# A change to a kernel

A Trainium2 kernel in Tile. Each change is traced through the code before it is run; then its result is given, and at the end why.

## The inputs

From the reference program:

~~~python
D_MODEL = 1024
BATCH = 1
SEQ = 256
DEPTH = 1
N_HEADS_A = 8
HEAD_DIM = 64
WIDTH_A = N_HEADS_A * HEAD_DIM
IDX_HEADS = 8
IDX_DIM = 64
TOPK_MAX = 256
N_HEADS_B = 8
WIDTH_B = N_HEADS_B * HEAD_DIM
N_BUCKETS = 32
MAX_DISTANCE = 128
PEER_HEADS = 8
N_KEYS = 128
N_EXPERTS = N_KEYS * N_KEYS
PEER_QDIM = 256
PEER_HALF = PEER_QDIM // 2
PEER_TOPK = 16
Q_BLOCK = 128
TOK_CHUNK = 128
EPS = 1e-6
IN_SPLIT_SIZES = (WIDTH_A, WIDTH_A, WIDTH_A,
                  IDX_HEADS * IDX_DIM, IDX_DIM, IDX_HEADS,
                  WIDTH_B, WIDTH_B, WIDTH_B,
                  D_MODEL, D_MODEL)
IN_WIDTH = 3 * WIDTH_A + IDX_HEADS * IDX_DIM + IDX_DIM + IDX_HEADS + 3 * WIDTH_B + 2 * D_MODEL
kernel_name = "hybrid_dsa_stickbreak_peer_block"
_drawn_inputs = setup_inputs
def setup_inputs(seed: int = 0) -> dict:
    key = jax.random.key(seed)
    ks = jax.random.split(key, 20)
    D = D_MODEL
    nrm = jax.random.normal
    x = nrm(ks[0], (BATCH, SEQ, D), jnp.float32)
    c = nrm(ks[1], (BATCH, D), jnp.float32)
    w_ada = nrm(ks[2], (DEPTH, D, 6 * D), jnp.float32) * (0.5 * D ** -0.5)
    b_ada = nrm(ks[3], (DEPTH, 6 * D), jnp.float32) * 0.01
    norm1_g = 1.0 + 0.05 * nrm(ks[4], (DEPTH, D), jnp.float32)
    norm2_g = 1.0 + 0.05 * nrm(ks[5], (DEPTH, D), jnp.float32)
    w_in = nrm(ks[6], (DEPTH, D, IN_WIDTH), jnp.float32) * D ** -0.5
    rel_bias = nrm(ks[7], (N_BUCKETS, N_HEADS_A), jnp.float32) * 0.5
    w_proj_a = nrm(ks[8], (DEPTH, WIDTH_A, D), jnp.float32) * WIDTH_A ** -0.5
    w_proj_b = nrm(ks[9], (DEPTH, WIDTH_B, D), jnp.float32) * WIDTH_B ** -0.5
    w_out = nrm(ks[10], (DEPTH, D, D), jnp.float32) * D ** -0.5
    peer_wq = nrm(ks[11], (DEPTH, D, PEER_HEADS * PEER_QDIM), jnp.float32) * D ** -0.5
    peer_sub_keys = nrm(ks[12], (DEPTH, PEER_HEADS, 2, N_KEYS, PEER_HALF), jnp.float32) * PEER_HALF ** -0.5
    peer_u = nrm(ks[13], (DEPTH, N_EXPERTS, D), jnp.float32) * D ** -0.5
    peer_v = nrm(ks[14], (DEPTH, N_EXPERTS, D), jnp.float32) * PEER_HEADS ** -0.5
    final_g = 1.0 + 0.05 * nrm(ks[15], (D,), jnp.float32)
    return {"x": x, "c": c, "w_ada": w_ada, "b_ada": b_ada, "norm1_g": norm1_g, "norm2_g": norm2_g,
            "w_in": w_in, "rel_bias": rel_bias, "w_proj_a": w_proj_a, "w_proj_b": w_proj_b,
            "w_out": w_out, "peer_wq": peer_wq, "peer_sub_keys": peer_sub_keys, "peer_u": peer_u,
            "peer_v": peer_v, "final_g": final_g}
def setup_inputs(seed=0):
    import zlib
    import numpy as np
    out = dict(_drawn_inputs(seed))
    spreads = {}
    factors = {'b_ada': 5.488, 'norm1_g': 4.382, 'norm2_g': 4.082, 'rel_bias': 3.143}
    for name, (base, spread) in spreads.items():
        noise = np.random.default_rng([zlib.crc32(name.encode()), seed]).standard_normal(out[name].shape)
        drawn = base * np.exp(spread * noise) if base else spread * noise
        out[name] = __import__('jax').numpy.asarray(drawn.astype(out[name].dtype))
    for name, factor in factors.items():
        out[name] = (out[name] * factor).astype(out[name].dtype)
    return out
~~~

## The kernel

This version passes the check below.

~~~python
import math
from contextlib import ExitStack
import numpy as np
import concourse.bass as bass
import concourse.tile as tile
from concourse import mybir
F32 = mybir.dt.float32
F32R = mybir.dt.float32r
F16 = mybir.dt.float16
BF = mybir.dt.bfloat16
U32 = mybir.dt.uint32
AF = mybir.ActivationFunctionType
OP = mybir.AluOpType
AX = mybir.AxisListType
PSUM = bass.MemoryType.PSUM
DRAM = bass.MemoryType.DRAM
P = 128
T = 256
D = 1024
ND = 8
EPS = 1e-6
NEG = -3.0e38
GONE = -3.3e38
MASK = -1.0e30
GS = 16384.0
N_BUCKETS = 32
IDX_SCALE = (64 ** -0.5) * (8 ** -0.5)
RAW_AHEAD = 4
SPLIT_AHEAD = 2
STASH = 46
class Stream:
    def __init__(self, nc, pools, items):
        self.nc, self.items = nc, items
        self.raw, self.hi, self.lo = pools
        self.raws, self.parts = {}, {}
        self.il = self.isp = self.ic = 0
    def load(self):
        src = self.items[self.il][1]
        t = self.raw.tile([P, D], F32, tag="raw", name="raw")
        self.nc.sync.dma_start(t, src)
        self.raws[self.il] = t
        self.il += 1
    def split(self):
        nc, i = self.nc, self.isp
        while self.il < min(len(self.items), i + RAW_AHEAD):
            self.load()
        kind, _, arg = self.items[i]
        raw = self.raws.pop(i)
        if kind == "vec":
            arg(raw)
        else:
            h = self.hi.tile([P, D], F32R, tag="h", name="wh")
            nc.scalar.activation(h, raw, AF.Copy)
            l = self.lo.tile([P, D], F32R, tag="l", name="wl")
            arg.tensor_sub(l, raw, h.bitcast(F32))
            self.parts[i] = (h, l)
        self.isp += 1
    def next(self):
        while self.items[self.ic][0] == "vec":
            if self.isp <= self.ic:
                self.split()
            self.ic += 1
        i, ahead = self.ic, 0
        while self.isp < len(self.items):
            if self.isp > i and sum(1 for k in self.parts if k > i) >= SPLIT_AHEAD:
                break
            self.split()
        self.ic += 1
        return self.parts.pop(i)
def body(tc, A, out, dbg=None):
    nc = tc.nc
    top = ExitStack()
    enter = top.enter_context
    enter(tc.manual_schedule())
    pool = lambda name, bufs, stack=enter, **k: stack(tc.tile_pool(name=name, bufs=bufs, **k))
    def tap(name, t):
        if dbg is not None and name in dbg:
            nc.sync.dma_start(dbg[name], t)
    cst = pool("cst", 1)
    ring = (pool("raw", RAW_AHEAD + 1), pool("hi", SPLIT_AHEAD + 2), pool("lo", SPLIT_AHEAD + 2))
    keep = pool("keep", 1)
    scr = pool("scr", 1, space=DRAM)
    mod = cst.tile([P, 48], F32, name="mod")
    par = cst.tile([P, 64], F32, name="par")
    def vec(j, after=None):
        def f(raw):
            nc.vector.tensor_tensor_reduce(junk, raw, cond, 1.0, par[:, j:j + 1], OP.mult, OP.add,
                                           accum_out=mod[:, j:j + 1])
            if after:
                after()
        return ("vec", A["ada"][j], f)
    V = nc.vector
    items = []
    for dt in range(ND):
        items += [vec(dt), vec(8 + dt, (lambda d: lambda: make_hn(d))(dt))]
        items += [("mat", A["w1"][dt, h], V) for h in range(2)]
    late = [vec(j) for j in range(16, 48)]
    for nm, n in (("w2", 29), ("wpa", 4), ("wpb", 4), ("wout", 8), ("wq", 16)):
        for i in range(n):
            items.append(("mat", A[nm][i], V))
            if late and (nm != "w2" or i >= 4):
                items.append(late.pop(0))
    assert not late
    n1, n2 = min(STASH - 2, 56), 36
    order, nu, nv = [], 0, 0
    while nv < 128:
        if nu < n1 or (nv == 64 and nu < 64 + n2):
            order.append(("u", nu))
            nu += 1
        elif nu <= nv:
            order.append(("u", nu))
            nu += 1
        else:
            order.append(("v", nv))
            nv += 1
            if nv > 64 and nu < 128:
                order.append(("u", nu))
                nu += 1
    k = 0
    for kind, i in order:
        first = (kind == "u" and (i < n1 or 64 <= i < 64 + n2))
        eng = nc.gpsimd if first and i % 2 == 0 else V
        items.append(("mat", A[kind][i], eng))
    S = Stream(nc, ring, items)
    ident = cst.tile([P, P], F32, name="ident")
    ones = cst.tile([P, P], F32, name="ones")
    nc.vector.memset(ones, 1.0)
    nc.gpsimd.affine_select(ident, ones, pattern=[[-1, P]], base=0, channel_multiplier=1,
                            compare_op=OP.is_equal, fill=0.0)
    low = cst.tile([P, P], F32, name="low")
    nc.gpsimd.affine_select(low, ones, pattern=[[-1, P]], base=0, channel_multiplier=1,
                            compare_op=OP.is_gt, fill=0.0)
    identb = cst.tile([P, P], BF, name="identb")
    nc.vector.tensor_copy(identb, ident)
    zb = cst.tile([P, P], BF, name="zb")
    nc.vector.memset(zb, 0.0)
    dmask = cst.tile([P, P], BF, name="dmask")
    nc.gpsimd.affine_select(dmask, zb, pattern=[[1, P]], base=0, channel_multiplier=-1,
                            compare_op=OP.is_gt, fill=MASK)
    iota = cst.tile([P, P], F32, name="iota")
    nc.gpsimd.iota(iota, pattern=[[1, P]], base=0, channel_multiplier=0, allow_small_or_imprecise_dtypes=True)
    iota16 = cst.tile([P, P], F16, name="iota16")
    nc.vector.tensor_copy(iota16, iota)
    iotab = cst.tile([P, 16], BF, name="iotab")
    nc.vector.tensor_copy(iotab, iota[:, :16])
    hh = keep.tile([P, ND, T], F32R, name="hh")
    hl = keep.tile([P, ND, T], F32R, name="hl")
    x2s = ExitStack()
    x2 = pool("x2p", 1, x2s.enter_context).tile([P, ND, T], F32, name="x2")
    mixs = ExitStack()
    mix = pool("mix", 1, mixs.enter_context)
    mw = pool("mw", 2, mixs.enter_context)
    cond = mix.tile([P, D], F32, name="cond")
    junk = mix.tile([P, D], BF, name="junk")
    nc.sync.dma_start(x2, A["xT"])
    nc.sync.dma_start(cond, A["c"].to_broadcast([P, D]))
    nc.sync.dma_start(par, A["par"])
    def rstd_of(ps, pl):
        v = pl.tile([P, T], F32, name="rv")
        nc.vector.tensor_scalar(v, ps, 1.0 / D, EPS, op0=OP.mult, op1=OP.add)
        s = pl.tile([P, T], F32, name="rs")
        nc.scalar.activation(s, v, AF.Sqrt)
        r = pl.tile([P, T], F32, name="rr")
        nc.vector.reciprocal(r, s)
        nc.vector.tensor_mul(s, r, r)
        nc.vector.scalar_tensor_tensor(v, s, -0.5, v, op0=OP.mult, op1=OP.mult)
        nc.vector.scalar_tensor_tensor(r, v, 1.5, r, op0=OP.add, op1=OP.mult)
        return r
    def three(ps, wh, wl, xh, xl, start, stop, **k):
        nc.tensor.matmul(ps, wh, xh, start=start, stop=False, **k)
        nc.tensor.matmul(ps, wh, xl, start=False, stop=False, **k)
        nc.tensor.matmul(ps, wl, xh, start=False, stop=stop, **k)
    xr = mix.tile([P, ND, T], F32, tag="b8", name="xr")
    g1 = cst.tile([P, 16], F32, name="g1")
    relb = mix.tile([N_BUCKETS, 8], F32, name="relb")
    oneh = mix.tile([N_BUCKETS, 384], F32, name="oneh")
    bias = mix.tile([P, 8, T], F32, tag="d8", name="bias")
    rscr = scr.tile([8, P, 385], F32, name="rscr")
    def make_hn(dt):
        nc.vector.scalar_tensor_tensor(g1[:, dt:dt + 1], mod[:, 8 + dt:9 + dt], 1.0, par[:, 48 + dt:49 + dt],
                                       op0=OP.add, op1=OP.mult)
        hn = mw.tile([P, T], F32, name="hn")
        nc.vector.tensor_scalar(hn, xr[:, dt], g1[:, dt:dt + 1], mod[:, dt:dt + 1], op0=OP.mult, op1=OP.add)
        nc.scalar.activation(hh[:, dt], hn, AF.Copy)
        nc.vector.tensor_sub(hl[:, dt], hn, hh[:, dt].bitcast(F32))
    p0s = ExitStack()
    p0 = pool("p0", 1, p0s.enter_context, space=PSUM)
    sq = mix.tile([P, ND, T], F32, tag="a8", name="sq")
    nc.scalar.activation(sq[:, :4], x2[:, :4], AF.Square)
    nc.scalar.activation(sq[:, 4:], x2[:, 4:], AF.Square)
    ss = p0.tile([P, 512], F32, name="ss")
    for dt in range(ND):
        nc.tensor.matmul(ss[:, :T], ones, sq[:, dt], start=dt == 0, stop=dt == ND - 1)
    rstd = rstd_of(ss[:, :T], mix)
    for dt in range(ND):
        nc.vector.tensor_mul(xr[:, dt], x2[:, dt], rstd)
    sg = mix.tile([P, D], F32, tag="r4", name="sg")
    nc.scalar.activation(sg, cond, AF.Sigmoid)
    nc.vector.tensor_mul(cond, cond, sg)
    nc.sync.dma_start(relb, A["relb"])
    nc.sync.dma_start(oneh, A["oneh"])
    relx = mix.tile([N_BUCKETS, 8, P], F32, tag="q4", name="relx")
    nc.vector.tensor_copy(relx, relb[:, :, None].to_broadcast([N_BUCKETS, 8, P]))
    for h in range(8):
        rb = p0.tile([P, 512], F32, tag=f"rb{h % 2}", name="rb")
        nc.tensor.matmul(rb[:, :384], relx[:, h], oneh, start=True, stop=True)
        rbs = mw.tile([P, 384], F32, tag="ex", name="rbs")
        nc.scalar.activation(rbs, rb[:, :384], AF.Copy)
        nc.sync.dma_start(rscr[h, :, :384], rbs)
        r = rscr[h]
        nc.sync.dma_start(bias[:, h], bass.AP(tensor=r.tensor, offset=r.offset + 127, ap=[[384, P], [1, T]]))
    p0s.close()
    p1s = ExitStack()
    p1 = pool("p1", 8, p1s.enter_context, space=PSUM)
    acc = [p1.tile([P, 512], F32, tag="a", name=f"a{i}") for i in range(8)]
    for dt in range(ND):
        for half in range(2):
            wh, wl = S.next()
            for jj in range(8):
                j = half * 8 + jj
                three(acc[j // 2][:, (j % 2) * T:(j % 2 + 1) * T], wh[:, jj * P:(jj + 1) * P],
                      wl[:, jj * P:(jj + 1) * P], hh[:, dt], hl[:, dt], dt == 0 and j % 2 == 0, dt == ND - 1,
                      skip_group_check=True)
    qi = mix.tile([P, 4, T], F32, tag="q4", name="qi")
    qa = mix.tile([P, 4, T], F32, name="qa")
    ka = mix.tile([P, 4, T], F32, name="ka")
    qb = mix.tile([P, 4, T], F32, name="qb")
    kb = mix.tile([P, 4, T], F32, name="kb")
    ki2 = mix.tile([P, T], F32, name="ki2")
    wiT = mix.tile([P, T], F32, name="wiT")
    c3 = lambda t, a: t[:, a:a + 2].rearrange("p a b -> p (a b)")
    nc.scalar.activation(ki2[:64], acc[2][:64, :T], AF.Copy)
    nc.scalar.activation(wiT[64:], acc[2][64:, :T], AF.Copy)
    nc.sync.dma_start(ki2[64:], ki2[:64])
    nc.vector.tensor_copy(c3(qi, 0), acc[0])
    nc.vector.tensor_copy(c3(qi, 2), acc[1])
    nc.scalar.activation(qa[:, 0], acc[2][:, T:], AF.Copy, scale=0.125)
    nc.scalar.activation(c3(qa, 1), acc[3], AF.Copy, scale=0.125)
    nc.scalar.activation(qa[:, 3], acc[4][:, :T], AF.Copy, scale=0.125)
    nc.vector.tensor_copy(ka[:, 0], acc[4][:, T:])
    nc.vector.tensor_copy(c3(ka, 1), acc[5])
    nc.vector.tensor_copy(ka[:, 3], acc[6][:, :T])
    nc.scalar.activation(qb[:, 0], acc[6][:, T:], AF.Copy, scale=0.125)
    nc.scalar.activation(c3(qb, 1), acc[7], AF.Copy, scale=0.125)
    p1s.close()
    tap("qi", qi)
    tap("qa", qa)
    tap("ka", ka)
    psm = pool("psm", 2, space=PSUM)
    pats = ExitStack()
    pat = pool("pat", 6, pats.enter_context, space=PSUM)
    at = lambda: pat.tile([P, 512], F32, tag="at", name="at")
    va = mix.tile([P, 2, 512], F32, name="va")
    vb = mix.tile([P, 2, 512], F32, name="vb")
    gate = [mix.tile([P, 8, T], F32, tag="b8", name="gateA"), mix.tile([P, 8, T], F32, tag="c8", name="gateB")]
    yh = [mix.tile([P, 4, T], F32R, name="yh0"), None]
    yl = [mix.tile([P, 4, T], F32R, name="yl0"), None]
    madd = [mix.tile([P, T], BF, name=f"madd{i}") for i in range(2)]
    def attention():
        wi = mix.tile([P, 2, 8], F32, name="wi")
        w = at()
        for tt in range(2):
            nc.tensor.transpose(w[:, tt * 64:tt * 64 + 64], wiT[64:, tt * P:(tt + 1) * P], ident[64:, 64:])
        nc.vector.tensor_copy(wi, w[:, :P].rearrange("p (a b) -> p a b", a=2)[:, :, :8])
        yield
        rels = {}
        for tt in (1, 0):
            n = (tt + 1) * P
            rel = mix.tile([P, 8, n], F32, tag="a8" if tt else "r4", name=f"rel{tt}")
            rels[tt] = rel
            per = 512 // n
            for h0 in range(0, 8, 2 * per):
                for e in range(2):
                    s = at()
                    r = slice(64 * e, 64 * e + 64)
                    for k in range(per):
                        nc.tensor.matmul(s[:, k * n:(k + 1) * n], qi[r, h0 // 2 + k, tt * P:(tt + 1) * P], ki2[r, :n],
                                         start=True, stop=True)
                    nc.scalar.activation(rel[:, h0 + e:h0 + 2 * per:2], s.rearrange("p (a b) -> p a b", a=per),
                                         AF.Relu)
                yield
        for tt in (1, 0):
            n = (tt + 1) * P
            rel = rels[tt]
            sc = mw.tile([P, T], F32, name="isc")[:, :n]
            nc.vector.tensor_scalar(sc, rel[:, 0], wi[:, tt, 0:1], 0.0, op0=OP.mult, op1=OP.add)
            for h in range(1, 8):
                nc.vector.scalar_tensor_tensor(sc, rel[:, h], wi[:, tt, h:h + 1], sc, op0=OP.mult, op1=OP.add)
            nc.vector.tensor_scalar(sc, sc, IDX_SCALE, None, op0=OP.mult)
            sm = mw.tile([P, T], F32, name="ism")[:, :n]
            nc.gpsimd.affine_select(sm, sc, pattern=[[-1, n]], base=tt * P, channel_multiplier=1,
                                    compare_op=OP.is_ge, fill=NEG)
            yield
            m8 = mw.tile([P, 8], F32, name="m8")
            for k in range(8):
                nc.vector.max(m8, sm)
                nc.vector.match_replace(sm, m8, sm, GONE)
                if k in (2, 5):
                    yield
            mk = mw.tile([P, T], BF, name="mk")[:, :n]
            nc.vector.tensor_scalar(mk, sm, GONE, MASK, op0=OP.not_equal, op1=OP.mult)
            nc.gpsimd.affine_select(madd[tt][:, :n], mk, pattern=[[-1, n]], base=tt * P, channel_multiplier=1,
                                    compare_op=OP.is_ge, fill=MASK)
            yield
        tap("madd", madd[1])
        units = [(tt, q) for tt in (1, 0) for q in range(2)]
        L, Pm = {}, {}
        def a1(i):
            tt, q = units[i]
            n, off = (tt + 1) * P, (1 - tt) * P
            lt = [at(), at()]
            for r in range(2):
                rr = slice(64 * r, 64 * r + 64)
                for e in range(2):
                    hp = 2 * q + e
                    nc.tensor.matmul(lt[r][:, e * T:e * T + n], qa[rr, hp, tt * P:(tt + 1) * P], ka[rr, hp, :n],
                                     start=True, stop=False)
                    nc.tensor.matmul(lt[r][:, e * T:e * T + n], identb, madd[tt][:, :n], start=False, stop=True)
            lg = mw.tile([P, 4, T], F32, tag="b4a", name="lg")
            st = mw.tile([P, 16], F32, name="st")
            for k in range(4):
                e, r = divmod(k, 2)
                nc.vector.tensor_tensor_reduce(lg[:, k, :n], lt[r][:, e * T:e * T + n], bias[:, 4 * q + k, off:off + n],
                                               1.0, NEG, OP.add, OP.max, accum_out=st[:, k:k + 1])
            nc.vector.tensor_scalar(st[:, 4:8], st[:, 0:4], -1.0, None, op0=OP.mult)
            for k in range(4):
                nc.scalar.activation(lg[:, k, :n], lg[:, k, :n], AF.Exp, bias=st[:, 4 + k:5 + k],
                                     accum_out=st[:, 8 + k:9 + k])
            nc.vector.reciprocal(st[:, 12:16], st[:, 8:12])
            for k in range(4):
                nc.vector.tensor_scalar(lg[:, k, :n], lg[:, k, :n], st[:, 12 + k:13 + k], None, op0=OP.mult)
            Pm[i] = lg
        def a2(i):
            tt, q = units[i]
            p = Pm.pop(i)
            ns = tt + 1
            pt = mw.tile([P, 8, P], F32, tag="b4b", name="pt")
            for e in range(2):
                tp = at()
                for k in range(2 * ns):
                    nc.tensor.transpose(tp[:, k * P:(k + 1) * P], p[:, 2 * e + k // ns, (k % ns) * P:(k % ns + 1) * P],
                                        ident)
                nc.scalar.activation(pt[:, e * 2 * ns:(e + 1) * 2 * ns].rearrange("p a b -> p (a b)"),
                                     tp[:, :2 * ns * P], AF.Copy)
            L[i] = pt
        def a3(i):
            tt, q = units[i]
            pt = L.pop(i)
            ns = tt + 1
            o = at()
            for k in range(4):
                e, r = divmod(k, 2)
                h = 4 * q + k
                for s in range(ns):
                    nc.tensor.matmul(o[64 * r:64 * r + 64, e * P:(e + 1) * P], va[:, s, h * 64:h * 64 + 64],
                                     pt[:, k * ns + s], start=s == 0, stop=s == ns - 1)
            ts = slice(tt * P, (tt + 1) * P)
            d = yh[0][:, 2 * q:2 * q + 2, ts]
            o3 = o[:, :T].rearrange("p (a b) -> p a b", a=2)
            nc.scalar.activation(d, o3, AF.Copy)
            nc.vector.tensor_sub(yl[0][:, 2 * q:2 * q + 2, ts], o3, d.bitcast(F32))
        for i in range(len(units) + 2):
            if i < len(units):
                a1(i)
            if 0 <= i - 1 < len(units):
                a2(i - 1)
            if 0 <= i - 2 < len(units):
                a3(i - 2)
            yield
        Z, E = {}, {}
        yh[1] = mix.tile([P, 4, T], F32R, tag="q4", name="yh1")
        yl[1] = mix.tile([P, 4, T], F32R, tag="r4", name="yl1")
        def b1(hp):
            lb = mw.tile([P, 2, 384], F32, tag="b4a", name="lb")
            lm = mw.tile([P, 2, 384], F32, tag="b4b", name="lm")
            ex = mw.tile([P, 2, 384], F32, name="ex")
            zs = []
            for r in range(2):
                rr = slice(64 * r, 64 * r + 64)
                z = at()
                zs.append(z)
                nc.tensor.matmul(z[:, :T], kb[rr, hp, :P], qb[rr, hp], start=True, stop=False, skip_group_check=True)
                nc.tensor.matmul(z[:, :P], identb, dmask, start=False, stop=True, skip_group_check=True)
                nc.tensor.matmul(z[:, T:384], kb[rr, hp, P:], qb[rr, hp, P:], start=True, stop=False,
                                 skip_group_check=True)
                nc.tensor.matmul(z[:, T:384], identb, dmask, start=False, stop=True, skip_group_check=True)
                nc.scalar.activation(ex[:, r], z[:, :384], AF.Abs)
            nc.scalar.activation(ex, ex, AF.Exp, scale=-1.0)
            nc.scalar.activation(ex, ex, AF.Ln, bias=1.0)
            for r in range(2):
                nc.vector.scalar_tensor_tensor(lb[:, r], zs[r][:, :384], 0.0, ex[:, r], op0=OP.min, op1=OP.subtract)
                nc.vector.tensor_sub(lm[:, r], lb[:, r], zs[r][:, :384])
            Z[hp] = (lb, lm)
        def b2(hp):
            lb, lm = Z.pop(hp)
            for r in range(2):
                s = at()
                nc.tensor.matmul(s[:, :T], low, lm[:, r, :T], start=True, stop=False, skip_group_check=True)
                nc.tensor.matmul(s[:, P:T], ones, lm[:, r, T:], start=False, stop=True, skip_group_check=True)
                nc.tensor.matmul(s[:, T:384], low, lm[:, r, T:], start=True, stop=True, skip_group_check=True)
                nc.vector.tensor_add(lb[:, r], lb[:, r], s[:, :384])
            nc.scalar.activation(lb, lb, AF.Exp)
            E[hp] = lb
        def b3(hp):
            a = E.pop(hp)
            o = at()
            for r in range(2):
                h = 2 * hp + r
                rr = slice(64 * r, 64 * r + 64)
                nc.tensor.matmul(o[rr, :T], vb[:, 0, h * 64:h * 64 + 64], a[:, r, :T], start=True, stop=False,
                                 skip_group_check=True)
                nc.tensor.matmul(o[rr, P:T], vb[:, 1, h * 64:h * 64 + 64], a[:, r, T:], start=False, stop=True,
                                 skip_group_check=True)
            nc.scalar.activation(yh[1][:, hp], o[:, :T], AF.Copy)
            nc.vector.tensor_sub(yl[1][:, hp], o[:, :T], yh[1][:, hp].bitcast(F32))
        for i in range(6):
            if i < 4:
                b1(i)
            if 0 <= i - 1 < 4:
                b2(i - 1)
            if 0 <= i - 2 < 4:
                b3(i - 2)
            yield
    bg = attention()
    steps = [0]
    def advance(gen):
        try:
            next(gen)
            steps[0] += 1
            return True
        except StopIteration:
            return False
    def col_piece(wh, wl, nk, xh, xl, o, jj):
        for k in range(nk):
            c = (jj * nk + k) * P
            three(o, wh[:, c:c + P], wl[:, c:c + P], xh[:, k], xl[:, k], k == 0, k == nk - 1)
    def val_piece(q, o2):
        wh, wl = S.next()
        for e in range(2):
            dt = 2 * q + e
            for tt in range(2):
                th, tl = hh[:, dt, tt * P:(tt + 1) * P], hl[:, dt, tt * P:(tt + 1) * P]
                mh, ml = wh[:, e * 512:(e + 1) * 512], wl[:, e * 512:(e + 1) * 512]
                nc.tensor.matmul(o2[tt], th, mh, start=dt == 0, stop=False)
                nc.tensor.matmul(o2[tt], th, ml, start=False, stop=False)
                nc.tensor.matmul(o2[tt], tl, mh, start=False, stop=dt == ND - 1)
    mm = lambda: psm.tile([P, 512], F32, tag="mm", name="mm")
    def values(dst):
        o2 = [mm(), mm()]
        for q in range(4):
            val_piece(q, o2)
            if q < 3:
                advance(bg)
        for tt in range(2):
            nc.scalar.activation(dst[:, tt], o2[tt], AF.Copy)
        advance(bg)
    def proj(dst, scale=1.0):
        wh, wl = S.next()
        o = mm()
        col_piece(wh, wl, ND, hh, hl, o[:, :T], 0)
        nc.scalar.activation(dst, o[:, :T], AF.Copy, scale=scale)
        advance(bg)
    values(va)
    proj(qb[:, 3], 0.125)
    for i in range(4):
        proj(kb[:, i])
    values(vb)
    for i in range(16):
        proj(gate[i // 8][:, i % 8])
    nc.scalar.activation(gate[0], gate[0], AF.Sigmoid)
    nc.scalar.activation(gate[1], gate[1], AF.Sigmoid)
    m1 = mix.tile([P, ND, T], F32, tag="a8", name="m1")
    ml = mix.tile([P, ND, T], F32R, name="ml")
    for i in range(4):
        wh, wl = S.next()
        o = mm()
        for jj in range(2):
            col_piece(wh, wl, 4, yh[0], yl[0], o[:, jj * T:(jj + 1) * T], jj)
        nc.vector.tensor_mul(c3(m1, 2 * i), o, c3(gate[0], 2 * i))
        advance(bg)
    while advance(bg):
        pass
    tap("yA", yh[0].bitcast(F32))
    tap("yB", yh[1].bitcast(F32))
    mh = mix.tile([P, ND, T], F32R, tag="d8", name="mh")
    for i in range(4):
        wh, wl = S.next()
        o = mm()
        for jj in range(2):
            col_piece(wh, wl, 4, yh[1], yl[1], o[:, jj * T:(jj + 1) * T], jj)
        m = mw.tile([P, 512], F32, name="m")
        nc.vector.tensor_mul(m, o, c3(gate[1], 2 * i))
        nc.vector.tensor_add(m, m, c3(m1, 2 * i))
        nc.scalar.activation(c3(mh, 2 * i), m, AF.Copy)
        nc.vector.tensor_sub(c3(ml, 2 * i), m, c3(mh, 2 * i).bitcast(F32))
    nc.vector.scalar_tensor_tensor(g1[:, 8:], mod[:, 32:40], 1.0, par[:, 56:64], op0=OP.add, op1=OP.mult)
    ss = at()
    sq = mix.tile([P, ND, T], F32, tag="c8", name="sq2")
    xr = mix.tile([P, ND, T], F32, tag="b8", name="xr2")
    for i in range(ND + 1):
        if i < ND:
            wh, wl = S.next()
            o = mm()
            col_piece(wh, wl, ND, mh, ml, o[:, :T], 0)
            nc.vector.scalar_tensor_tensor(x2[:, i], o[:, :T], mod[:, 16 + i:17 + i], x2[:, i], op0=OP.mult,
                                           op1=OP.add)
            nc.scalar.activation(sq[:, i], x2[:, i], AF.Square)
        if i > 0:
            nc.tensor.matmul(ss[:, :T], ones, sq[:, i - 1], start=i == 1, stop=i == ND)
    tap("x2", x2)
    rstd = rstd_of(ss[:, :T], mix)
    xscr = scr.tile([2, P, D], F32, name="xscr")
    gscr = scr.tile([8, P], F32, name="gscr")
    tp = at()
    nc.tensor.transpose(tp[:8, :P], mod[:, 40:48], ident)
    gr = mix.tile([8, P], F32, tag="rv", name="gr")
    nc.vector.tensor_copy(gr, tp[:8, :P])
    nc.sync.dma_start(gscr, gr)
    for q in range(4):
        tt, d0 = divmod(q * 512, D)
        tp = at()
        for e in range(4):
            nc.tensor.transpose(tp[:, e * P:(e + 1) * P], x2[:, d0 // P + e, tt * P:(tt + 1) * P], ident)
        xt = mw.tile([P, 512], F32, tag="m", name="xt")
        nc.scalar.activation(xt, tp, AF.Copy)
        nc.sync.dma_start(xscr[tt, :, d0:d0 + 512], xt)
    for dt in range(ND):
        nc.vector.tensor_mul(xr[:, dt], x2[:, dt], rstd)
        hn = mw.tile([P, T], F32, name="hn")
        nc.scalar.activation(hn, xr[:, dt], AF.Identity, bias=mod[:, 24 + dt:25 + dt], scale=g1[:, 8 + dt:9 + dt])
        nc.scalar.activation(hh[:, dt], hn, AF.Copy)
        nc.vector.tensor_sub(hl[:, dt], hn, hh[:, dt].bitcast(F32))
    pats.close()
    mixs.close()
    x2s.close()
    gps = pool("gps", 2, space=PSUM)
    scs = ExitStack()
    sps = pool("sps", 4, scs.enter_context, space=PSUM)
    main = pool("main", 1)
    work = pool("work", 2)
    stash = pool("stash", STASH)
    oneb = pool("oneb", 3)
    G = []
    i1T = main.tile([P, T], F32, name="i1T")
    i2T = main.tile([P, T], F32, name="i2T")
    i2T2 = main.tile([P, T], F32, name="i2T2")
    gh = main.tile([P, T], F32, name="gh")
    gl = main.tile([P, T], F32, name="gl")
    tks = ExitStack()
    tk = pool("tk", 1, tks.enter_context)
    tw = pool("tw", 2, tks.enter_context)
    sk = [tk.tile([P, D], F32, name=f"sk{i}") for i in range(2)]
    for i in range(2):
        nc.sync.dma_start(sk[i], A["sk"][i])
    V1 = [tk.tile([P, 8, 16], F32, name=f"V1{i}") for i in range(2)]
    V2 = [tk.tile([P, 8, 16], F32, name=f"V2{i}") for i in range(2)]
    I1 = [tk.tile([P, 8, 16], U32, name=f"I1{i}") for i in range(2)]
    I2 = [tk.tile([P, 8, 16], U32, name=f"I2{i}") for i in range(2)]
    TV = [tk.tile([P, 8, 16], F32, name=f"TV{i}") for i in range(2)]
    TP = [tk.tile([P, 8, 16], U32, name=f"TP{i}") for i in range(2)]
    scores = {}
    def top16(src, n, v, ix):
        tmp = tw.tile([P, T], F32, name="tmp")[:, :n]
        nc.vector.max(v[:, 0:8], src)
        nc.vector.max_index(ix[:, 0:8], v[:, 0:8], src)
        nc.vector.match_replace(tmp, v[:, 0:8], src, GONE)
        nc.vector.max(v[:, 8:16], tmp)
        nc.vector.max_index(ix[:, 8:16], v[:, 8:16], tmp)
    def lookup(sel, vals, o):
        eq = tw.tile([P, 8, 16, 16], BF, name="eq")
        for h in range(8):
            nc.vector.tensor_tensor(eq[:, h], sel[:, h, :, None].to_broadcast([P, 16, 16]),
                                    iotab[:, None, :].to_broadcast([P, 16, 16]), op=OP.is_equal)
            nc.vector.tensor_tensor(eq[:, h], eq[:, h], vals[:, h, None, :].to_broadcast([P, 16, 16]), op=OP.mult)
        nc.vector.tensor_reduce(o, eq, op=OP.add, axis=AX.X)
    def topk():
        for h in range(8):
            while h not in scores:
                yield 0
            s = scores.pop(h)
            for tt in range(2):
                top16(s[:, tt * 2], P, V1[tt][:, h], I1[tt][:, h])
                yield 1100
                top16(s[:, tt * 2 + 1], P, V2[tt][:, h], I2[tt][:, h])
                yield 1100
                cand = tw.tile([P, 16, 16], F32, name="cand")
                nc.vector.tensor_tensor(cand, V1[tt][:, h, :, None].to_broadcast([P, 16, 16]),
                                        V2[tt][:, h, None, :].to_broadcast([P, 16, 16]), op=OP.add)
                top16(cand.rearrange("p a b -> p (a b)"), T, TV[tt][:, h], TP[tt][:, h])
                yield 2000
        for tt in range(2):
            e = tw.tile([P, 8, 16], F32, name="e")
            nc.vector.tensor_tensor(e, TV[tt], TV[tt][:, :, 0:1].to_broadcast([P, 8, 16]), op=OP.subtract)
            nc.scalar.activation(e, e, AF.Exp)
            sm = tw.tile([P, 8], F32, name="sm")
            ab = tw.tile([P, 8, 16], U32, name="ab")
            sel = [tw.tile([P, 8, 16], BF, name=f"sel{i}") for i in range(2)]
            lst = [tw.tile([P, 8, 16], BF, name=f"lst{i}") for i in range(2)]
            nc.vector.tensor_scalar(ab, TP[tt], 4, None, op0=OP.logical_shift_right)
            nc.vector.tensor_copy(sel[0], ab)
            nc.vector.tensor_scalar(ab, TP[tt], 15, None, op0=OP.bitwise_and)
            nc.vector.tensor_copy(sel[1], ab)
            nc.vector.tensor_copy(lst[0], I1[tt])
            nc.vector.tensor_copy(lst[1], I2[tt])
            yield 1300
            nc.vector.tensor_reduce(sm, e, op=OP.add, axis=AX.X)
            nc.vector.reciprocal(sm, sm)
            nc.vector.tensor_tensor(e, e, sm[:, :, None].to_broadcast([P, 8, 16]), op=OP.mult)
            ix = [tw.tile([P, 8, 16], F32, name=f"ix{i}") for i in range(2)]
            for c in range(2):
                lookup(sel[c], lst[c], ix[c])
                yield 7000
            tp = gps.tile([P, 512], F32, tag="g", name="tp")
            for k, src in enumerate((ix[0], ix[1], e)):
                nc.tensor.transpose(tp[:, k * P:(k + 1) * P], src.rearrange("p a b -> p (a b)"), ident)
            ts = slice(tt * P, (tt + 1) * P)
            nc.scalar.activation(i1T[:, ts], tp[:, :P], AF.Copy)
            nc.scalar.activation(i2T[:, ts], tp[:, P:2 * P], AF.Copy)
            nc.scalar.activation(gl[:, ts], tp[:, 2 * P:3 * P], AF.Copy, scale=GS)
            g16 = tw.tile([P, P], F16, name="g16")
            nc.vector.tensor_copy(g16, gl[:, ts])
            nc.vector.tensor_copy(gh[:, ts], g16)
            nc.vector.tensor_sub(gl[:, ts], gl[:, ts], gh[:, ts])
            yield 700
        nc.vector.tensor_scalar(i2T2, i2T, -64.0, None, op0=OP.add)
        tap("i1T", i1T)
        tap("i2T", i2T)
        tap("gh", gh)
    def build(half):
        if not half:
            tks.close()
            G.append(pool("G", 1).tile([P, 64, T], F32, name="G"))
        ix2 = i2T2 if half else i2T
        prev = None
        for t0 in range(0, T + 8, 8):
            cur = None
            if t0 < T:
                o = oneb.tile([P, 8, T], F16, name="o")
                for k in range(8):
                    t = t0 + k
                    nc.vector.tensor_scalar(o[:, k, :P], iota16, i1T[:, t:t + 1], None, op0=OP.is_equal)
                    nc.vector.tensor_scalar(o[:, k, P:P + 64], iota16[:, :64], ix2[:, t:t + 1], gh[:, t:t + 1],
                                            op0=OP.is_equal, op1=OP.mult)
                    nc.vector.tensor_scalar(o[:, k, P + 64:], iota16[:, :64], ix2[:, t:t + 1], gl[:, t:t + 1],
                                            op0=OP.is_equal, op1=OP.mult)
                cur = (o, t0)
            if prev:
                o, tb = prev
                gp = gps.tile([P, 512], F32, tag="g", name="gp")
                for k in range(8):
                    d = gp[:, k * 64:(k + 1) * 64]
                    nc.tensor.matmul(d, o[:, k, :P], o[:, k, P:P + 64], start=True, stop=False)
                    nc.tensor.matmul(d, o[:, k, :P], o[:, k, P + 64:], start=False, stop=True)
                nc.scalar.activation(G[0][:, :, tb:tb + 8].rearrange("p i k -> p k i"),
                                     gp.rearrange("p (k i) -> p k i", k=8), AF.Copy, scale=1.0 / GS)
            prev = cur
            yield 2300
    def chain(*gens):
        for g in gens:
            yield from g
    state = {"left": 0.0}
    def run(gen, budget):
        state["left"] += budget
        while state["left"] > 0:
            try:
                c = next(gen)
            except StopIteration:
                state["left"] = 0.0
                return False
            if c == 0:
                state["left"] = 0.0
                return True
            state["left"] -= c
        return True
    bg = chain(topk(), build(0))
    qs = {}
    def score(h):
        sp = sps.tile([P, 512], F32, tag="s", name="sp")
        for tt in range(2):
            for c in range(2):
                nc.tensor.matmul(sp[:, (tt * 2 + c) * P:(tt * 2 + c + 1) * P], qs[c][:, tt * P:(tt + 1) * P],
                                 sk[h // 4][:, ((h % 4) * 2 + c) * P:((h % 4) * 2 + c + 1) * P], start=True, stop=True)
        s = tk.tile([P, 4, P], F32, name=f"s{h}")
        nc.scalar.activation(s.rearrange("p a b -> p (a b)"), sp, AF.Copy)
        scores[h] = s
        if h == 0:
            tap("s0", s)
    for j in range(16):
        wh, wl = S.next()
        o = mm()
        col_piece(wh, wl, ND, hh, hl, o[:, :T], 0)
        if j % 2 == 0 and j > 0:
            score(j // 2 - 1)
        q = tw.tile([P, T], F32, tag=f"q{j % 2}", name=f"q{j % 2}")
        nc.scalar.activation(q, o[:, :T], AF.Copy)
        qs[j % 2] = q
        run(bg, 1200)
    tiles = {}
    accs = []
    def u_tile(i):
        wh, wl = S.next()
        o = mm()
        col_piece(wh, wl, ND, hh, hl, o[:, :T], 0)
        g = stash.tile([P, T], F32, tag="ge", name="ge")
        nc.scalar.activation(g, o[:, :T], AF.Gelu)
        tiles[i] = g
    def coef(i):
        c = work.tile([P, T], F32, name="c")
        nc.vector.tensor_mul(c, tiles.pop(i), G[0][:, i % 64])
        ch = work.tile([P, T], F32R, name="ch")
        nc.scalar.activation(ch, c, AF.Copy)
        cl = work.tile([P, T], F32R, name="cl")
        nc.vector.tensor_sub(cl, c, ch.bitcast(F32))
        return ch, cl
    def v_tile(i, cc):
        ch, cl = cc
        wh, wl = S.next()
        for tt in range(2):
            ts = slice(tt * P, (tt + 1) * P)
            for k, (a, b) in enumerate(((ch, wh), (ch, wl), (cl, wh))):
                for half in range(2):
                    nc.tensor.matmul(accs[tt * 2 + half], a[:, ts], b[:, half * 512:(half + 1) * 512],
                                     start=i == 0 and k == 0, stop=i == 127 and k == 2, skip_group_check=True)
    score(7)
    nextc = {}
    for n, (kind, i) in enumerate(order):
        if kind == "u":
            u_tile(i)
            first = i < n1 or 64 <= i < 64 + n2
            if first:
                run(bg, 2000 if i % 2 == 0 else 1300)
        else:
            if i == 0:
                while run(bg, 3000):
                    pass
                scs.close()
                acp = pool("acp", 1, space=PSUM)
                accs = [acp.tile([P, 512], F32, name=f"acc{q}") for q in range(4)]
            if i == 64:
                while run(bg, 3000):
                    pass
            cc = nextc.pop(i) if i in nextc else coef(i)
            if i + 1 in tiles and i + 1 != 64:
                nextc[i + 1] = coef(i + 1)
            v_tile(i, cc)
            if i == 63:
                bg = build(1)
                state["left"] = 0.0
    raw = lambda nm: ring[0].tile([P, D], F32, tag="raw", name=nm)
    xt, g2, fg = [raw("xt0"), raw("xt1")], raw("g2"), raw("fg")
    nc.sync.dma_start(g2, gscr.rearrange("a b -> (a b)")[None, :].to_broadcast([P, D]))
    nc.sync.dma_start(fg, A["fg"].to_broadcast([P, D]))
    for tt in range(2):
        nc.sync.dma_start(xt[tt], xscr[tt])
    y = [ring[2].tile([P, D], F32, tag="l", name=f"y{tt}") for tt in range(2)]
    st = main.tile([P, 2, 8], F32, name="fst")
    for tt in range(2):
        for half in range(2):
            hs = slice(half * 512, (half + 1) * 512)
            nc.vector.tensor_mul(y[tt][:, hs], accs[tt * 2 + half], g2[:, hs])
            nc.vector.tensor_add(y[tt][:, hs], y[tt][:, hs], xt[tt][:, hs])
            nc.scalar.activation(xt[tt][:, hs], y[tt][:, hs], AF.Square, accum_out=st[:, tt, half:half + 1])
        a = st[:, tt]
        nc.vector.tensor_add(a[:, 2:3], a[:, 0:1], a[:, 1:2])
        nc.vector.tensor_scalar(a[:, 2:3], a[:, 2:3], 1.0 / D, EPS, op0=OP.mult, op1=OP.add)
        nc.scalar.activation(a[:, 3:4], a[:, 2:3], AF.Sqrt)
        nc.vector.reciprocal(a[:, 4:5], a[:, 3:4])
        nc.vector.tensor_mul(a[:, 5:6], a[:, 4:5], a[:, 4:5])
        nc.vector.scalar_tensor_tensor(a[:, 5:6], a[:, 5:6], -0.5, a[:, 2:3], op0=OP.mult, op1=OP.mult)
        nc.vector.scalar_tensor_tensor(a[:, 6:7], a[:, 5:6], 1.5, a[:, 4:5], op0=OP.add, op1=OP.mult)
        for half in range(2):
            hs = slice(half * 512, (half + 1) * 512)
            nc.vector.scalar_tensor_tensor(y[tt][:, hs], y[tt][:, hs], a[:, 6:7], fg[:, hs], op0=OP.mult, op1=OP.mult)
            nc.sync.dma_start(out[tt * P:(tt + 1) * P, hs], y[tt][:, hs])
    top.close()
def t5_buckets():
    n = np.maximum(255 - np.arange(384), 0)
    nf = np.maximum(n, 1).astype(np.float32)
    large = 16 + (np.log(nf / 16) / math.log(128 / 16) * 16).astype(np.int32)
    return np.where(n < 16, n, np.minimum(large, N_BUCKETS - 1))
def pack(i):
    C = np.ascontiguousarray
    f = {k: np.asarray(v) for k, v in i.items()}
    A = {}
    A["xT"] = C(f["x"][0].T.reshape(ND, P, T).transpose(1, 0, 2))
    A["c"] = C(f["c"])
    A["ada"] = C(f["w_ada"][0].T.reshape(48, P, D))
    A["par"] = C(np.concatenate([f["b_ada"][0].reshape(48, P).T, f["norm1_g"][0].reshape(8, P).T,
                                 f["norm2_g"][0].reshape(8, P).T], axis=1))
    w = f["w_in"][0]
    off = np.cumsum([0, 512, 512, 512, 512, 64, 8, 512, 512, 512, 1024, 1024])
    qa, ka, va, qi, ki, wi, qb, kb, vb, ga, gb = [w[:, a:b] for a, b in zip(off[:-1], off[1:])]
    z = np.zeros((D, 56), np.float32)
    w1 = np.concatenate([qi, ki, wi, z, qa, ka, qb[:, :384]], axis=1)
    A["w1"] = C(w1.reshape(ND, P, 2, D).transpose(0, 2, 1, 3))
    cols = lambda m: m.reshape(-1, P, m.shape[1] // P, P).transpose(2, 1, 0, 3).reshape(m.shape[1] // P, P, -1)
    vals = lambda m: m.reshape(4, 2, P, 512).transpose(0, 2, 1, 3).reshape(4, P, D)
    A["w2"] = C(np.concatenate([vals(va), cols(qb[:, 384:]), cols(kb), vals(vb), cols(ga), cols(gb)]))
    pair = lambda m: cols(m).reshape(4, 2, P, 512).transpose(0, 2, 1, 3).reshape(4, P, D)
    A["wpa"] = C(pair(f["w_proj_a"][0]))
    A["wpb"] = C(pair(f["w_proj_b"][0]))
    A["wout"] = C(cols(f["w_out"][0]))
    A["wq"] = C(cols(f["peer_wq"][0]))
    A["sk"] = C(f["peer_sub_keys"][0].transpose(3, 0, 1, 2).reshape(P, 2, D).transpose(1, 0, 2))
    A["u"] = C(f["peer_u"][0].reshape(P, P, ND, P).transpose(1, 3, 2, 0).reshape(P, P, D))
    A["v"] = C(f["peer_v"][0].reshape(P, P, D).transpose(1, 0, 2))
    A["fg"] = C(f["final_g"][None, :])
    A["relb"] = C(f["rel_bias"])
    A["oneh"] = (t5_buckets()[None, :] == np.arange(N_BUCKETS)[:, None]).astype(np.float32)
    return A
def kernel(**inputs):
    import concourse.bacc as _bacc
    from concourse.bass_utils import run_bass_kernel_spmd as _run
    nc = _bacc.Bacc("TRN2", target_bir_lowering=False, num_devices=1)
    arrays, aps = {}, {}
    for name, a in pack(inputs).items():
        arrays[f"in_{name}"] = a
        aps[name] = nc.dram_tensor(f"in_{name}", a.shape, mybir.dt.from_np(a.dtype), kind="ExternalInput").ap()
    o = nc.dram_tensor("out_0_dram", (T, D), F32, kind="ExternalOutput").ap()
    with tile.TileContext(nc) as tc:
        body(tc, aps, o)
    r = _run(nc, [arrays], core_ids=[0])
    return r.results[0]["out_0_dram"].reshape(1, T, D)
~~~

## The check

Each version is built for the chip and then run in the instruction-level simulator with its race detector on. The run must end, and the outputs must be finite and agree with the reference within bounds. A version can fail by a data race, a semaphore race, a deadlock, NaN or inf, wrong values, a read of memory that it has not written, or a refusal by the build. The simulator fills memory that was never written with NaN and refuses most reads of bytes that still belong to an earlier tile. Tile gives a tile its slot at its first write; tiles of one tag take their slots in the order in which the code first writes them, while other ready work may be reordered; a deadlock over slots is found when the kernel is built. The race detector takes semaphore waits and drains, with what follows from them, as order. Queue order serves between TensorE's matmuls and transposes, except in the row-tile case below; on another engine it does not order a compute instruction's write after an earlier compute instruction's read, whatever the distance. It also counts as data races, when nothing orders them, two engines on one PSUM bank and 32-partition quadrant, reads included; two matmuls from different row tiles of one tiling mode into one bank and quadrant; and two Pool instructions in which different Q7 cores both read or both write the same 16 partitions, the cores being counted from each operand's start partition. A wait on an engine's compute instruction covers its earlier compute instructions. Most reads of SBUF or PSUM bytes last written under another tensor's name are refused, padding included.

## Change 1, to the kernel above

~~~diff
--- before.py
+++ after.py
@@ -28,6 +28,7 @@
 RAW_AHEAD = 4
 SPLIT_AHEAD = 2
 STASH = 46
+TB = 16
 class Stream:
     def __init__(self, nc, pools, items):
         self.nc, self.items = nc, items
@@ -139,8 +140,8 @@
                             compare_op=OP.is_gt, fill=MASK)
     iota = cst.tile([P, P], F32, name="iota")
     nc.gpsimd.iota(iota, pattern=[[1, P]], base=0, channel_multiplier=0, allow_small_or_imprecise_dtypes=True)
-    iota16 = cst.tile([P, P], F16, name="iota16")
-    nc.vector.tensor_copy(iota16, iota)
+    iota16 = cst.tile([P, P, TB], F16, name="iota16")
+    nc.vector.tensor_copy(iota16, iota[:, :, None].to_broadcast([P, P, TB]))
     iotab = cst.tile([P, 16], BF, name="iotab")
     nc.vector.tensor_copy(iotab, iota[:, :16])
     hh = keep.tile([P, ND, T], F32R, name="hh")
@@ -206,9 +207,9 @@
         nc.tensor.matmul(rb[:, :384], relx[:, h], oneh, start=True, stop=True)
         rbs = mw.tile([P, 384], F32, tag="ex", name="rbs")
         nc.scalar.activation(rbs, rb[:, :384], AF.Copy)
-        nc.sync.dma_start(rscr[h, :, :384], rbs)
+        nc.gpsimd.dma_start(rscr[h, :, :384], rbs)
         r = rscr[h]
-        nc.sync.dma_start(bias[:, h], bass.AP(tensor=r.tensor, offset=r.offset + 127, ap=[[384, P], [1, T]]))
+        nc.gpsimd.dma_start(bias[:, h], bass.AP(tensor=r.tensor, offset=r.offset + 127, ap=[[384, P], [1, T]]))
     p0s.close()
     p1s = ExitStack()
     p1 = pool("p1", 8, p1s.enter_context, space=PSUM)
@@ -537,15 +538,15 @@
     scs = ExitStack()
     sps = pool("sps", 4, scs.enter_context, space=PSUM)
     main = pool("main", 1)
-    work = pool("work", 2)
+    work = pool("work", 3)
     stash = pool("stash", STASH)
-    oneb = pool("oneb", 3)
+    oneb = pool("oneb", 2)
     G = []
-    i1T = main.tile([P, T], F32, name="i1T")
-    i2T = main.tile([P, T], F32, name="i2T")
-    i2T2 = main.tile([P, T], F32, name="i2T2")
-    gh = main.tile([P, T], F32, name="gh")
-    gl = main.tile([P, T], F32, name="gl")
+    i1T = main.tile([P, T], F16, name="i1T")
+    i2T = main.tile([P, T], F16, name="i2T")
+    i2T2 = main.tile([P, T], F16, name="i2T2")
+    gh = main.tile([P, T], F16, name="gh")
+    gl = main.tile([P, T], F16, name="gl")
     tks = ExitStack()
     tk = pool("tk", 1, tks.enter_context)
     tw = pool("tw", 2, tks.enter_context)
@@ -616,11 +617,10 @@
             ts = slice(tt * P, (tt + 1) * P)
             nc.scalar.activation(i1T[:, ts], tp[:, :P], AF.Copy)
             nc.scalar.activation(i2T[:, ts], tp[:, P:2 * P], AF.Copy)
-            nc.scalar.activation(gl[:, ts], tp[:, 2 * P:3 * P], AF.Copy, scale=GS)
-            g16 = tw.tile([P, P], F16, name="g16")
-            nc.vector.tensor_copy(g16, gl[:, ts])
-            nc.vector.tensor_copy(gh[:, ts], g16)
-            nc.vector.tensor_sub(gl[:, ts], gl[:, ts], gh[:, ts])
+            gt = tw.tile([P, P], F32, name="gt")
+            nc.scalar.activation(gt, tp[:, 2 * P:3 * P], AF.Copy, scale=GS)
+            nc.scalar.activation(gh[:, ts], gt, AF.Copy)
+            nc.vector.tensor_sub(gl[:, ts], gt, gh[:, ts])
             yield 700
         nc.vector.tensor_scalar(i2T2, i2T, -64.0, None, op0=OP.add)
         tap("i1T", i1T)
@@ -632,29 +632,31 @@
             G.append(pool("G", 1).tile([P, 64, T], F32, name="G"))
         ix2 = i2T2 if half else i2T
         prev = None
-        for t0 in range(0, T + 8, 8):
+        for t0 in range(0, T + TB, TB):
             cur = None
             if t0 < T:
-                o = oneb.tile([P, 8, T], F16, name="o")
-                for k in range(8):
-                    t = t0 + k
-                    nc.vector.tensor_scalar(o[:, k, :P], iota16, i1T[:, t:t + 1], None, op0=OP.is_equal)
-                    nc.vector.tensor_scalar(o[:, k, P:P + 64], iota16[:, :64], ix2[:, t:t + 1], gh[:, t:t + 1],
-                                            op0=OP.is_equal, op1=OP.mult)
-                    nc.vector.tensor_scalar(o[:, k, P + 64:], iota16[:, :64], ix2[:, t:t + 1], gl[:, t:t + 1],
-                                            op0=OP.is_equal, op1=OP.mult)
-                cur = (o, t0)
+                ts = slice(t0, t0 + TB)
+                bc = lambda a, n: a[:, None, ts].to_broadcast([P, n, TB])
+                o1 = oneb.tile([P, P, TB], F16, name="o1")
+                nc.vector.tensor_tensor(o1, iota16, bc(i1T, P), op=OP.is_equal)
+                o2 = oneb.tile([P, 2, 64, TB], F16, name="o2")
+                oh = oneb.tile([P, 64, TB], F16, name="oh")
+                nc.vector.tensor_tensor(oh, iota16[:, :64], bc(ix2, 64), op=OP.is_equal)
+                nc.vector.tensor_tensor(o2[:, 0], oh, bc(gh, 64), op=OP.mult)
+                nc.vector.tensor_tensor(o2[:, 1], oh, bc(gl, 64), op=OP.mult)
+                cur = (o1, o2, t0)
             if prev:
-                o, tb = prev
-                gp = gps.tile([P, 512], F32, tag="g", name="gp")
-                for k in range(8):
-                    d = gp[:, k * 64:(k + 1) * 64]
-                    nc.tensor.matmul(d, o[:, k, :P], o[:, k, P:P + 64], start=True, stop=False)
-                    nc.tensor.matmul(d, o[:, k, :P], o[:, k, P + 64:], start=False, stop=True)
-                nc.scalar.activation(G[0][:, :, tb:tb + 8].rearrange("p i k -> p k i"),
-                                     gp.rearrange("p (k i) -> p k i", k=8), AF.Copy, scale=1.0 / GS)
+                o1, o2, tb = prev
+                for q in range(0, TB, 8):
+                    gp = gps.tile([P, 512], F32, tag="g", name="gp")
+                    for k in range(8):
+                        d = gp[:, k * 64:(k + 1) * 64]
+                        nc.tensor.matmul(d, o1[:, :, q + k], o2[:, 0, :, q + k], start=True, stop=False)
+                        nc.tensor.matmul(d, o1[:, :, q + k], o2[:, 1, :, q + k], start=False, stop=True)
+                    nc.scalar.activation(G[0][:, :, tb + q:tb + q + 8].rearrange("p i k -> p k i"),
+                                         gp.rearrange("p (k i) -> p k i", k=8), AF.Copy, scale=1.0 / GS)
             prev = cur
-            yield 2300
+            yield 3000
     def chain(*gens):
         for g in gens:
             yield from g
~~~

### Trace

1. The hunks, in order.
 - `TB = 16` is a new constant.
 - `iota16` (pool `cst`) goes from [P, P] to [P, P, TB] F16 and is filled by a broadcast copy of `iota`.
 - The two `rscr` DMAs (write, then skewed read into `bias`) move from `nc.sync` to `nc.gpsimd`.
 - `work` goes from 2 to 3 buffers and `oneb` from 3 to 2. `i1T`, `i2T`, `i2T2`, `gh`, `gl` go from F32 to F16.
 - `topk` replaces `g16` by `gt` (F32, pool `tw`). `gh` is written by ScalarE and `gl` by a VectorE subtract.
 - placeholder

2. `iota16`. `iota[:, :, None].to_broadcast([P, P, TB])` has a zero inner step, and the copy writes all 2048 elements from a tile that the Pool iota filled. Values 0 to 127 are exact in F16. Its size is 128*16*2 = 4096 B per partition against 256 B before, so `cst` grows by 3840 B, permanently. That goes into the totals of steps 7 and 8.

3. The `rscr` DMAs. Does the skewed read touch bytes never written? It reads index 384p + 127 + t, which is 385p + (127 + t - p). At p = 0, t = 0 the column is 127; at p = 127, t = 0 it is 0; at p = 0, t = 255 it is 382. Columns stay in 0..382 and the write covers 0..383. The dependency from write to read is on the tile `rscr`, which Tile tracks. Neither DMA transposes or touches PSUM, so the Pool queue may carry both. Closed.

4. The F16 index tiles. ScalarE writes `i1T` and `i2T` from PSUM into SBUF, and integers up to 127 are exact. `i2T2` runs from -64 to 63, exact. `gt` is GS times a gate, at most 16384, below the F16 maximum. `gh = F16(gt)` is read back by `tensor_sub(gl, gt, gh)`, and the residual is stored as F16. The old code also rounded gl, when it multiplied into the F16 tile `o`. Both writers of `gh` and `gl` come before any reader in `build`, since `build(0)` is chained after `topk`. Values stay equivalent.

5. `build`, shapes. At t0 = 0, `bc(i1T, P)` is `i1T[:, None, 0:16]` broadcast to [P, 128, 16], matching `o1` and `iota16`. `bc(ix2, 64)` gives [P, 64, 16], matching `oh`; `o2[:, 0]` and `o2[:, 1]` are [P, 64, 16]. At t0 = 112 the slice is 112:128, and at t0 = 240 it is 240:256. The last trip, t0 = 256, builds nothing and consumes `tb = 240`. In each trip q = 0 and 8: `o1[:, :, q + k]` is [P, 128] with step 16 and `o2[:, 0, :, q + k]` is [P, 64] with step 16. Each has its partitions in dim 0, and both are legal operands. The output column group k*64 runs to 512, one bank. The copy writes `G[0][:, :, tb + q:tb + q + 8]`, ending at 248..255. Correct indices.

6. `build`, slots and banks. `oneb` has two slots per tag. When trip n writes its `o1`, slot n%2 was last used by trip n-2, whose matmuls were issued in trip n-1, so the needed release precedes the request in program order: no cycle. `gps` has two banks under tag `g`; each step asks for two, each evacuated by the copy that follows its matmuls. Each pair starts with `start=True` and finishes before the next k, so no open group loses its bits; finished columns are data only, which a later flag leaves alone. Closed. `work` at 3 buffers only adds freedom.

7. Space in the main phase. Does the larger set fit? Per partition, in bytes, after the change:
 - `cst`: mod 192, par 256, ident, ones, low, iota 4*512, identb, zb, dmask 3*256, iota16 4096, iotab 32, g1 64 = 7456.
 - `raw` 5*4096 + `hi` 4*4096 + `lo` 4*4096 = 53248.
 - `keep`: 2*8192 = 16384.
 - `main`: 5*512 + 64 = 2624.
 - `work`: 3*3*1024 = 9216.
 - `stash`: 46*1024 = 47104.
 - `oneb`: 2*(4096 + 4096 + 2048) = 20480.
 - `G`: 64*256*4 = 65536, opened after `tks.close()`.
 The sum is 222048 B. The Trainium skill's SBUF page puts usable space on trn2 at about 208 KiB, 212992 B, after the descriptor scratch. The total is 9056 B above that. The old code: 222048 - 3840 - 8192 - 3072 + 2560 = 209504 B, which fits with 3488 B to spare, consistent with the passing version.

8. Space in the earlier phase, which the builder would meet sooner. `cst` 7456, ring 53248, `keep` 16384, `x2` 8192.
 `mix`: cond 4096, junk 2048, b8 8192, relb 32, oneh 1536, d8 8192, a8 8192, rv/rs/rr 3072, r4 4096, q4 4096, qa/ka/qb/kb 16384, ki2 and wiT 2048, va/vb 8192, c8 8192, yh0/yl0 8192, madd 1024, wi 64, ml 8192 = 95840.
 `mw`: 2*(hn 1024 + ex 3072 + isc 1024 + ism 1024 + m8 32 + mk 512 + b4a 4096 + b4b 4096 + st 64 + m 2048) = 33984.
 The sum is 215104 B, or 2112 B above 212992. Before the change it was 211264, 1728 B below. The new `iota16` alone crosses the line here.

9. Does some pool close first and make room? `mixs` and `x2s` close before `main` opens, and `tks` before `G`; both are already counted so. `stash`, `oneb`, `work`, `main`, `keep`, the ring and `cst` are all open when `G` opens, and `build(1)` still uses `oneb` later. The `tk`/`tw` phase is smaller: 30720 + 23616 = 54336 B against 65536 for `G`. Nothing offsets the growth.

10. Weighing. The indices, the F16 values, the slot order and the Pool-queue DMAs hold. The one fault is space: two phases exceed the usable partition, one by 2112 B and one by 9056 B, on every schedule, and it would be met at the build before anything runs. The remaining doubt is that the limit is quoted as approximate, though the old totals sit just beneath it. The forecast is a refusal by the build for lack of SBUF.

Verdict before the run: the build refuses it (chance of passing: 10 in 100).

### Result

The version was refused by the build.

~~~text
ValueError: Not enough space for pool "mw" with 33.1875 kb per partition, max_allocated=0 in MemoryType.SB. There was 30.96875 kb per partition left
  Pool allocated at kernel.py:76
  line 823, in kernel: body(tc, aps, o)
  line 777, in body: top.close()
~~~

## Trying a fix

Steps 8 and 7 found it. Pool `mw` is step 8's 33984 B, 33.1875 kb, against 30.96875 kb left, hence 2272 B over. The repair must clear both phases: `iota16` moves to `main`, opened after `mixs` closes, and `TB` drops to 8.

~~~diff
--- before.py
+++ after.py
@@ -29,5 +29,5 @@
 SPLIT_AHEAD = 2
 STASH = 46
-TB = 16
+TB = 8
 class Stream:
     def __init__(self, nc, pools, items):
@@ -141,6 +141,4 @@
     iota = cst.tile([P, P], F32, name="iota")
     nc.gpsimd.iota(iota, pattern=[[1, P]], base=0, channel_multiplier=0, allow_small_or_imprecise_dtypes=True)
-    iota16 = cst.tile([P, P, TB], F16, name="iota16")
-    nc.vector.tensor_copy(iota16, iota[:, :, None].to_broadcast([P, P, TB]))
     iotab = cst.tile([P, 16], BF, name="iotab")
     nc.vector.tensor_copy(iotab, iota[:, :16])
@@ -543,4 +541,6 @@
     oneb = pool("oneb", 2)
     G = []
+    iota16 = main.tile([P, P, TB], F16, name="iota16")
+    nc.vector.tensor_copy(iota16, iota[:, :, None].to_broadcast([P, P, TB]))
     i1T = main.tile([P, T], F16, name="i1T")
     i2T = main.tile([P, T], F16, name="i2T")
~~~

The early phase falls by 4096 B to 211008, against a limit of 212832 implied by the message. The main phase loses 2048 B of `iota16` and 10240 B of `oneb`, giving 209760, so 3072 B stay free. `build` then makes 33 trips, one `gp` bank each, and its last slice is 248:256. `iota` stays live in `cst` for the moved copy. The remaining risk is an F16 or Pool-queue fault that the refusal hid, which looks small. Chance of passing: 88 in 100.

The patched version passed the check.

The patch cures the fault. Passing confirms that all pools now fit and that the F16 and Pool-queue risk did not appear (the patched version was not run on a chip). The exact limit and each patched line alone stay unproven. It gives up half of the 16-token batch, which returns `build` to the 8 tokens a trip of the kernel before the change but keeps the broadcast compares, and `yield 3000`, set for 16 tokens, could be retuned. "33 trips, one `gp` bank each" is false: the first trip takes none.

## Why change 1 failed

The deciding rule is the build's: a pool must fit in what the pools open beside it leave. It holds in every phase, and growth in `cst` counts in each one, because `cst` stays open to the end. Before the change `mw` had 1568 B to spare, which the growth of `iota16` alone exceeds. The main phase had 3328 B to spare, and there the larger `oneb` and `work` add to the overrun. The Trainium skill's SBUF page gives the room only as about 208 KiB.

On a chip. The build refuses this version, so no program exists and nothing reaches a chip.

The trace in hindsight. The forecast was right and by the true cause; step 8 decided it. Its sum for `mw` is exact.

The limit of 212992 B was taken from an approximate figure, and the message implies 212832 B. So step 8's "2112 B above 212992" is 2272 B over the real limit and its "1728 B below" is 1568 B. Step 7's "9056 B above that" is 9216 B, its "3488 B to spare" is 3328 B, and step 10 repeats the two overruns. All the pool sums recount correctly. Step 5's "In each trip q = 0 and 8" and step 6's "each step asks for two" are false of the first trip, where `prev` is `None` and no bank is taken; the conclusions of both steps stand.

The refusal settles the doubt about the approximate limit but names only `mw`, so the main-phase overrun rests on the count. The patched version removes both overruns. Its pass agrees with the trace on the indices, the F16 values, the slot order and the Pool-queue DMAs, though it ran with `TB = 8` only.

To carry over. When a tile grows, add up every phase in which its pool is open, not only the phase that uses the tile. Do not rest a close call on 208 KiB exactly: the message here implies a limit 160 B lower.
